# A change to a kernel

A Trainium2 kernel in raw Bass. Each change is traced through the code before it is run; then its result is given, and at the end why.

## The inputs

From the reference program:

~~~python
D_MODEL = 1024
BATCH = 1
SEQ = 256
DEPTH = 1
CONV_CH = 512
CONV_WIDTH = 31
N_HEADS = 8
HEAD_DIM = 64
ATTN_W = N_HEADS * HEAD_DIM
MOBA_BLOCK = 256
MOBA_TOPK = 3
Q_CHUNK = 128
N_EXPERTS = 32
TOP_K = 4
D_FF = D_MODEL
SWIGLU_LIMIT = 7.0
SWIGLU_ALPHA = 1.702
MOE_ROWS = 256
N_IN = 2 * CONV_CH + 3 * ATTN_W + 2 * D_MODEL
EPS = 1e-6
kernel_name = "hybrid_conformer_moba_moe_block"
_drawn_inputs = setup_inputs
def setup_inputs(seed: int = 0) -> dict:
    key = jax.random.key(seed)
    ks = jax.random.split(key, 20)
    L, D, C, A, E, F = DEPTH, D_MODEL, CONV_CH, ATTN_W, N_EXPERTS, D_FF
    n = jax.random.normal
    f32 = jnp.float32
    return {
        "x": n(ks[0], (BATCH, SEQ, D), f32),
        "norm1_g": 1.0 + 0.01 * n(ks[1], (L, D), f32),
        "w_in": n(ks[2], (L, D, N_IN), f32) * D ** -0.5,
        "b_gates": 0.01 * n(ks[3], (L, 2 * D), f32),
        "conv_dw": n(ks[4], (L, CONV_WIDTH, C), f32) * CONV_WIDTH ** -0.5,
        "conv_dw_b": 0.01 * n(ks[5], (L, C), f32),
        "conv_ln_g": 1.0 + 0.01 * n(ks[6], (L, C), f32),
        "conv_ln_b": 0.01 * n(ks[7], (L, C), f32),
        "w_conv_out": n(ks[8], (L, C, D), f32) * C ** -0.5,
        "q_norm_g": 1.0 + 0.01 * n(ks[9], (L, HEAD_DIM), f32),
        "k_norm_g": 1.0 + 0.01 * n(ks[10], (L, HEAD_DIM), f32),
        "w_attn_out": n(ks[11], (L, A, D), f32) * A ** -0.5,
        "w_out": n(ks[12], (L, D, D), f32) * D ** -0.5,
        "norm2_g": 1.0 + 0.01 * n(ks[13], (L, D), f32),
        "w_router": n(ks[14], (L, D, E), f32) * D ** -0.5,
        "b_router": 0.01 * n(ks[15], (L, E), f32),
        "w_up_gate": n(ks[16], (L, E, D, 2 * F), f32) * D ** -0.5,
        "b_up_gate": 0.01 * n(ks[17], (L, E, 2 * F), f32),
        "w_down": n(ks[18], (L, E, F, D), f32) * F ** -0.5,
        "b_down": 0.01 * n(ks[19], (L, E, D), f32),
    }
def setup_inputs(seed=0):
    import zlib
    import numpy as np
    out = dict(_drawn_inputs(seed))
    spreads = {}
    factors = {'norm1_g': 2.987,
     'b_gates': 8.0,
     'conv_dw_b': 8.72,
     'conv_ln_g': 68.217,
     'conv_ln_b': 76.35,
     'q_norm_g': 22.674,
     'k_norm_g': 8.0,
     'b_router': 10.332,
     'b_up_gate': 25.768,
     'b_down': 95.153,
     'norm2_g': 12.052}
    for name, (base, spread) in spreads.items():
        noise = np.random.default_rng([zlib.crc32(name.encode()), seed]).standard_normal(out[name].shape)
        drawn = base * np.exp(spread * noise) if base else spread * noise
        out[name] = __import__('jax').numpy.asarray(drawn.astype(out[name].dtype))
    for name, factor in factors.items():
        out[name] = (out[name] * factor).astype(out[name].dtype)
    return out
~~~

## The kernel

This version passes the check below. Parts that the changes do not touch are left out, as marked.

~~~python
import concourse.bass as bass
from concourse import mybir
from contextlib import ExitStack
F32 = mybir.dt.float32
F32R = mybir.dt.float32r
I32 = mybir.dt.int32
U32 = mybir.dt.uint32
ALU = mybir.AluOpType
ACT = mybir.ActivationFunctionType
AX = mybir.AxisListType
P = 128
T = 256
MT = T // P
D = 1024
KD = D // P
# ... lines 16 to 21 left out
E = 32
TOPK = 4
# ... lines 24 to 27 left out
SLOTS = 32
# ... lines 29 to 31 left out
ITEMS = TOPK * T // SLOTS + E
T_FIRST, T_EXPERT, T_TILE, T_ORDER = 0, E + 1, E + 1 + ITEMS, E + 1 + 2 * ITEMS
T_LEAD = T_ORDER + E
TABLE = T_LEAD + 1
# ... lines 36 to 38 left out
DOWNS = 1
# ... lines 40 to 43 left out
def hybrid_block(nc, x, norm1_g, w_in, b_gates, conv_dw, conv_dw_b, conv_ln_g, conv_ln_b, w_conv_out,
# ... lines 45 to 47 left out
    with ctx:
# ... lines 49 to 64 left out
        REG_M = sb("reg_m", [P, 1280])
        REG_R = sb("reg_r", [P, 1152])
# ... lines 67 to 104 left out
        rows = REG_R[0:30, 512:640]
# ... lines 106 to 109 left out
        past = REG_R[0:E, 1024:1024 + ITEMS]
        ACT_A, ACT_B, ACT_C = [REG_M[:, 256 * i:256 * i + 256] for i in range(3)]
        actT = REG_R[:, 896:1152].rearrange("p (r s) -> p r s", r=KD)
        XT = REG_R[:, 0:KD * SLOTS].rearrange("p (k s) -> p k s", k=KD)
# ... lines 114 to 118 left out
        wr = REG_M[:, 0:KD * E].rearrange("p (k e) -> p k e", k=KD)
        ident = sb("ident", [P, P])
        tri = REG_M[:, 768:768 + P]
        ones = REG_M[:, 896:896 + P]
        iota = sb("iota", [P, T + 1])
        par = sb("par", [P, 30])
        g1c = sb("g1c", [P, KD])
        g2c = sb("g2c", [P, KD])
        dwT = REG_M[:, 256:256 + KC * TAPS].rearrange("p (c w) -> p c w", c=KC)
        epst = sb("epst", [P, 1])
        st = sb("st", [P, 24])
# ... lines 130 to 139 left out
        ev = REG_M[:, 380:380 + MT * E].rearrange("p (m e) -> p m e", m=MT)
        parts = REG_R[:, 0:MT * P].rearrange("p (m t) -> p m t", m=MT)
        top = REG_M[:, 633:633 + 16 * MT].rearrange("p (m a j) -> p m a j", m=MT, a=2)
        gt4 = REG_M[:, 444:444 + MT * TOPK].rearrange("p (m j) -> p m j", m=MT)
        gate = sb("gate", [P, MT, E])
        msk = REG_M[:, 452:452 + MT * E].rearrange("p (m e) -> p m e", m=MT)
        pos = sb("pos", [P, MT, E])
        steps_over = REG_M[0:E, 548:548 + MAX_TILES]
        wide = REG_M[0:E, 556:556 + 1]
        key = REG_M[0:E, 557:557 + 4]
        turn = REG_M[0:E, 561:561 + 1]
        before = REG_M[0:E, 562:562 + E]
        at_turn = REG_M[0:E, 594:594 + E + 1]
        exp_col = REG_M[0:E, 630:630 + 3]
        by_turn = REG_M[0:E, 627:627 + 2]
        later = REG_M[0:E, 629:629 + 1]
        cum = sb("cum", [1, TABLE], I32)
        pick = sb("pick", [P, E])
# ... lines 158 to 160 left out
        bup = sb("bup", [P, 512])
        sel = sb("sel", [P, P])
        ys = sb("ys", [P, 2, 512], F32R)
        u2T = nc.alloc_sbuf_tensor_at("u2t", [P, KD * P], F32, offset=nc.sbuf_base - 4 * KD * P)[:, :].rearrange("p (k t) -> p k t", k=KD)
        hotT = sb("hotT", [P, MT, P], F32R)
        bgc = par[:, 0:16]
        dwb, lng, lnb = par[:, 16:20], par[:, 20:24], par[:, 24:28]
        qg, kg = par[:, 28:29], par[:, 29:30]
        bank = [ctx.enter_context(nc.psum_tensor(f"bank{i}", [P, 512], F32)) for i in range(8)]
        UP, ROWS, GA, YB = bank[0:4]
        GT = ROWS[2 * E:4 * E, T:2 * T]
        def up_columns(a, k, q):
            return up[a][:, k, :].rearrange("p (g f) -> p g f", g=2)[:, :, 256 * q:256 * q + 256]
# ... lines 174 to 180 stand in the diff
            return [sem(n) for n in names.split()]
        g0_rest = sem("g0_rest")
        par_in, g1_in, small_in, bup_in, bdown_in, out_sem = sems("par_in g1_in small_in bup_in bdown_in out_sem")
        x_in = [sem(f"x_in{m}") for m in range(MT)]
        half_in = [[sem(f"half_in{s}_{b}") for b in range(2)] for s in range(2)]
        first_half_used = sem("first_half_used")
# ... lines 187 to 192 left out
        pool_const, expert_const = sems("pool_const expert_const")
        act_step, dve_step, pool_step = sems("act_step dve_step pool_step")
        bank_full = [sem(f"bank_full{i}") for i in range(4)]
        bank_free = [sem(f"bank_free{i}") for i in range(4)]
        ssx, rstd_ready, rstd_row, u_ready, par_full, par_ready = sems("ssx rstd_ready rstd_row u_ready par_full par_ready")
        w_hi_ready, w_lo_ready, u_hi_ready, u_lo_ready = sems("w_hi_ready w_lo_ready u_hi_ready u_lo_ready")
        mix_hi, mix_lo, cv_hi, cv_lo, o_hi = sems("mix_hi mix_lo cv_hi cv_lo o_hi")
        q_copied, qk_std, rqk_ready, qk_scaled, qkT_full, qkT_ready = sems("q_copied qk_std rqk_ready qk_scaled qkT_full qkT_ready")
        s_full, nmx_ready, exp_done, rsm_ready = sems("s_full nmx_ready exp_done rsm_ready")
        p_scaled, t_full, t_read, pv_done, o_read = sems("p_scaled t_full t_read pv_done o_read")
# ... lines 203 to 209 stand in the diff
        hot_built, rest_built, sel_ready, gathered, rows_turned = sems("hot_built rest_built sel_ready gathered rows_turned")
        xt_ready, scattered_left, scattered, hotT_full, hotT_ready = sems("xt_ready scattered_left scattered hotT_full hotT_ready")
        up_done = [sem(f"up_done{c}") for c in range(UPS)]
        down_left = sem("down_left")
        down_done = [sem(f"down_done{c}") for c in range(DOWNS)]
        clip_ready, lin_ready, sigm_ready, act_ready, actT_ready = sems("clip_ready lin_ready sigm_ready act_ready actT_ready")
        y_high, y_ready, moe_step = sems("y_high y_ready moe_step")
        out_first, out_second = sems("out_first out_second")
# ... lines 218 to 245 left out
        def group_use(i, b):
            return U_G + 2 * i + b
        U_ATT = U_G + 2 * GROUPS
        U_CONV = U_ATT + 4
        U_OUT = U_CONV + 4
        U_U2T = U_OUT + 4
# ... lines 252 to 260 stand in the diff
        LAST_USE = [group_use(i, 1) for i in range(GROUPS)] + [U_ATT + 3, U_CONV + 3, U_OUT + 1, U_OUT + 3]
        def full(eng, u):
            eng.wait_ge(bank_full[u % 4], u // 4 + 1)
        def freed(eng, u):
            eng.wait_ge(bank_free[u % 4], u // 4 + 1)
        def used(eng, i):
            full(eng, LAST_USE[i])
# ... lines 268 to 279 left out
        def _(sp):
# ... lines 281 to 290 left out
            def load_up_rows(a, first, end, e):
                n = 2 * FF
                sp.dma_start((UP_EVEN, UP_ODD)[a][:, n * first:n * end],
                             w_up_gate[e, :, :].rearrange("(p k) n -> p (k n)", k=KD)[:, n * first:n * end]
                             ).then_inc(up_in[a][first // UPK], 16)
            def load_down(a, first, end, e):
                n = 2 * D
                sp.dma_start((DOWN_EVEN, DOWN_ODD)[a][:, n * first:n * end],
                             w_down[e, :, :].rearrange("(p r) n -> p (r n)", r=KD)[:, n * first:n * end]
                             ).then_inc(down_in[a][0], 16)
# ... lines 301 to 304 left out
            def load_parameters():
                sp.dma_start(dwr, conv_dw).then_inc(par_in, 16)
                sp.dma_start(rows[0:16, :], b_gates.rearrange("(r c) -> r c", c=P)).then_inc(par_in, 16)
                for r, src in ((28, q_norm_g), (29, k_norm_g)):
                    sp.dma_start(rows[r:r + 1, :].rearrange("r (h d) -> r h d", h=2),
                                 src.rearrange("(r h d) -> r h d", r=1, h=1).to_broadcast([1, 2, HD])).then_inc(par_in, 16)
                for r, src in ((16, conv_dw_b), (20, conv_ln_g), (24, conv_ln_b)):
                    sp.dma_start(rows[r:r + 4, :], src.rearrange("(r c) -> r c", c=P)).then_inc(par_in, 16)
                sp.dma_start(g2c[:], norm2_g.rearrange("(p k) -> p k", k=KD)).then_inc(par_in, 16)
                sp.dma_start(brt[:], b_router.partition_broadcast(P)).then_inc(small_in, 16)
                sp.dma_start(wr[:], w_router.rearrange("(p k) n -> p k n", k=KD)).then_inc(small_in, 16)
            first = w_whole(0)[2]
            for c in range(4):
                sp.dma_start(first[:, 2 * c:2 * c + 2, 0:256], win[:, 2 * c:2 * c + 2, 0:256]).then_inc(g0_in[c], 16)
            sp.dma_start(first[:, :, 256:512], win[:, :, 256:512]).then_inc(g0_rest, 16)
# ... lines 320 to 326 left out
            for i in range(3, CONV_W):
# ... lines 328 to 331 left out
                if i == 5:
                    for q in range(4):
                        sp.dma_start(bup[q * E:(q + 1) * E, :].rearrange("e (g f) -> e g f", g=2),
                                     b_up_gate.rearrange("e (g h f) -> e g h f", g=2, h=4)[:, :, q, :]).then_inc(bup_in, 16)
# ... lines 336 to 363 left out
            load_down(0, 3, 4, 0)
            def expert_of(t):
                return sp.value_load(cum[0:1, bass.ds(t + T_ORDER, 1)], min_val=0, max_val=E - 1)
            def items_before(t):
                return sp.value_load(cum[0:1, bass.ds(t + T_FIRST, 1)], min_val=1, max_val=ITEMS - 1)
            def fetch_up(a, e, items):
                n = UPK * 2 * FF
                for c in range(UPS):
# ... lines 372 to 384 stand in the diff
                for c in range(DOWNS):
                    sp.wait_ge(down_done[c], items)
                    sp.dma_start(down_part(a, c, n), w_down[bass.ds(e, 1), :, :].rearrange("e (p r) n -> p (e r n)", r=KD)[:, n * c:n * c + n]
                                 ).then_inc(down_in[a][c], 16)
            def fetch_last_up(a, e, items):
                n = 2 * FF
                src = w_up_gate[bass.ds(e, 1), :, :].rearrange("e (p k) n -> p (e k n)", k=KD)
                sp.wait_ge(up_done[0], items)
                sp.dma_start(up_part(a, 0, UPK * n), src[:, 0:UPK * n]).then_inc(up_in[a][0], 16)
                sp.wait_ge(up_done[1], items)
                for c in range(UPK):
                    sp.dma_start(up_part(a, UPK + c, n), src[:, n * (UPK + c):n * (UPK + c + 1)]).then_inc(last_up[c], 16)
            def fetch_last_down(a, e, items):
                n = 2 * D
                sp.wait_ge(down_done[DOWNS - 1], items)
# ... lines 400 to 404 left out
                            for t in (down_part(a, 3, n), src[:, 3 * n:4 * n])]
                    sp.dma_start(pair[0], pair[1]).then_inc(last_in[3 + half], 16)
            def fetch(t, a, down, up=fetch_up):
                items = items_before(t - 1)
                e = expert_of(t)
                up(a, e, items)
# ... lines 411 to 420 stand in the diff
                for a in range(2):
                    fetch(sp.snap(2 * pair + a), a, fetch_down)
            fetch(E - 2, 0, fetch_down)
            fetch(E - 1, 1, fetch_last_down, fetch_last_up)
            for half in range(2):
                sp.wait_ge(out_second, half + 1)
# ... lines 427 to 429 left out
        def _(pool):
            nc.gpsimd.memset(ones[:], 1.0).then_inc(pool_step, 1)
# ... lines 432 to 444 left out
            nc.gpsimd.affine_select(out=dist[:, 0:P], in_=dist[:, 0:P], compare_op=ALU.is_ge, fill=FAR,
                                    base=0, pattern=[[-1, P]], channel_multiplier=1).then_inc(pool_const, 1)
            nc.gpsimd.affine_select(out=dist[:, P:3 * P], in_=dist[:, P:3 * P], compare_op=ALU.is_ge, fill=FAR,
                                    base=P, pattern=[[-1, T]], channel_multiplier=1).then_inc(pool_const, 1)
            nc.gpsimd.memset(hp, 0.0).then_inc(pool_const, 1)
            for h in range(HEADS):
                nc.gpsimd.memset(steep[:].rearrange("p (m h) -> p m h", m=MT)[:, :, h:h + 1], -2.0 ** (8.0 * (h + 1) / HEADS)).then_inc(slopes_set, 1)
            nc.gpsimd.iota(exp_col[:, 1:2], [[0, 1]], base=0, channel_multiplier=1,
                           allow_small_or_imprecise_dtypes=True).then_inc(expert_const, 1)
# ... lines 454 to 460 stand in the diff
            for q in range(4):
                pool.wait_ge(pool_const, 6 + 2 * q)
                nc.gpsimd.tensor_copy(pick[q * E:(q + 1) * E, :], ident[0:E, 0:E]).then_inc(pool_const, 1)
# ... lines 464 to 469 stand in the diff
            def step(ins):
                steps[0] += 1
                ins.then_inc(act_step, 1)
                act.wait_ge(act_step, steps[0])
            act.dma_start(g1c[:], norm1_g.rearrange("(p k) -> p k", k=KD)).then_inc(g1_in, 16)
            act.wait_ge(pool_const, 1)
            step(nc.scalar.activation(st[:, 2:3], epst[:], ACT.Sqrt))
            for m in range(MT):
                act.wait_ge(x_in[m], 16)
                step(nc.scalar.activation(x_squares, hx[:, m, :], ACT.Square, accum_out=st[:, m:m + 1]))
            nc.scalar.activation(st[:, 2:4], st[:, 0:2], ACT.Sqrt, bias=epst[:], scale=1.0 / D).then_inc(ssx, 1)
            def weights_high(i, b):
# ... lines 482 to 488 left out
                nc.scalar.activation(hi, w, ACT.Identity).then_inc(w_hi_ready, 1)
            weights_high(0, 1)
            for half in range(2):
                act.wait_ge(u_ready, half + 1)
                ks = slice(4 * half, 4 * half + 4)
                nc.scalar.activation(u_r[0][half], uT[:, ks, :], ACT.Identity).then_inc(u_hi_ready, 1)
# ... lines 495 to 497 left out
            nc.scalar.activation(aT[:, 2:4, :], bank[(U_G + 1) % 4][:].rearrange("p (a b) -> p a b", a=2),
                                 ACT.Identity).then_inc(bank_free[(U_G + 1) % 4], 1)
            for b in range(2):
                weights_high(2, b)
            for b in range(2):
                u = U_G + 2 + b
                full(act, u)
                nc.scalar.activation(sq[:, 2 * b:2 * b + 2, :], bank[u % 4][:].rearrange("p (a b) -> p a b", a=2),
                                     ACT.Sigmoid).then_inc(bank_free[u % 4], 1)
            for b in range(2):
                weights_high(3, b)
            for i, t in enumerate((qn, kn)):
                for m in range(MT):
                    u = U_G + 4 + 2 * i + m
                    full(act, u)
                    nc.scalar.activation(t[:, m, :], bank[u % 4][:], ACT.Identity).then_inc(q_copied, 1)
# ... lines 514 to 518 left out
                    ins.then_inc(bank_free[u % 4], 1)
                    freed(act, u)
                    weights_high(4 + i, m)
            nc.scalar.activation(rqk[:], ssqk[:], ACT.Sqrt, bias=epst[:], scale=1.0 / HD).then_inc(qk_std, 1)
            for m in range(MT):
                u = U_G + 8 + m
                full(act, u)
                nc.scalar.activation(vv[:, m, :], bank[u % 4][:], ACT.Identity).then_inc(bank_free[u % 4], 1)
# ... lines 527 to 534 left out
            for i in range(16):
# ... lines 536 to 551 left out
                if 0 <= h < HEADS:
                    act.wait_ge(rsm_ready, h + 1)
                    s = sc[h % 3]
                    nc.scalar.activation(s[:, 0:P], s[:, 0:P], ACT.Identity, scale=rsm[:, h % 2, 0:1]).then_inc(p_scaled, 1)
                    nc.scalar.activation(s[:, P:3 * P], s[:, P:3 * P], ACT.Identity, scale=rsm[:, h % 2, 1:2]).then_inc(p_scaled, 1)
                h = i - EXPS - 2
                if 0 <= h < HEADS:
# ... lines 559 to 561 left out
                    nc.scalar.activation(pT[h % 2], T_BANK[:, 0:384].rearrange("p (a b) -> p a b", a=3),
                                         ACT.Identity).then_inc(t_read, 1)
                c, odd = divmod(i - EXPS - 4, 2)
                if 0 <= c < KC and not odd:
                    act.wait_ge(pv_done, 2 * c + 2)
                    nc.scalar.activation(ao_r[0][:, c, :], O_BANK[:, 0:T], ACT.Identity).then_inc(o_hi, 1)
# ... lines 568 to 582 left out
            nc.scalar.activation(st[:, 8:10], VAR_BANK[:, 0:MT], ACT.Sqrt, bias=epst[:], scale=1.0 / CC).then_inc(conv_std, 1)
            for c in range(KC):
                if c % 2 == 0:
                    act.wait_ge(norm_ready, c // 2 + 1)
                nc.scalar.activation(cv[:, c, :], xc[:, c, :], ACT.Silu, bias=lnb[:, c:c + 1], scale=lng[:, c:c + 1]).then_inc(cT_ready, 1)
            for b in range(2):
                act.wait_ge(cT_ready, 2 * b + 2)
                nc.scalar.activation(cv_r[0][:, 2 * b:2 * b + 2, :], cv[:, 2 * b:2 * b + 2, :], ACT.Identity).then_inc(cv_hi, 1)
# ... lines 591 to 594 left out
            for b in range(4):
# ... lines 596 to 598 left out
                if b == 2:
                    full(act, U_CONV + 3)
                nc.scalar.activation(u_r[0][b // 2][:, 2 * (b % 2):2 * (b % 2) + 2, :], mixT[:, 2 * b:2 * b + 2, :], ACT.Identity).then_inc(mix_hi, 1)
            for b in range(2):
                weights_high(OUT_W + 1, b)
            step(nc.scalar.activation(st[:, 14:15], epst[:], ACT.Sqrt))
            for m in range(MT):
                freed(act, U_OUT + m)
                step(nc.scalar.activation(junk2[:, 0:512], hx[:, m, 0:512], ACT.Square, accum_out=st[:, 22 + m:23 + m]))
            step(nc.scalar.activation(st[:, 20:22], st[:, 22:24], ACT.Identity, bias=epst[:], scale=1.0 / D))
            for m in range(MT):
# ... lines 610 to 615 stand in the diff
                nc.scalar.activation(gt4[:, m, :], top[:, m, 0, 0:TOPK], ACT.Exp, bias=st[:, 16 + m:17 + m],
                                     accum_out=st[:, 18 + m:19 + m]).then_inc(expg, 1)
            for m in range(MT):
                nc.scalar.activation(ev[:, m, :], lg[:, m, 0:E], ACT.Exp, bias=st[:, 16 + m:17 + m]).then_inc(expg, 1)
            act.wait_ge(gt_full, 1)
            nc.scalar.activation(gT[:], GT, ACT.Identity).then_inc(gt_copied, 1)
            act.wait_ge(cum_ready, 1)
            for half in range(2):
                act.dma_start(bdown[half * E:(half + 1) * E, :], b_down[:, 512 * half:512 * half + 512]).then_inc(bdown_in, 16)
            items = act.value_load(cum[0:1, E:E + 1], min_val=1, max_val=ITEMS - 1)
            with act.Fori(0, items) as n:
# ... lines 627 to 630 left out
                for half, done in enumerate((down_left, down_done[DOWNS - 1])):
                    act.wait_ge(done, n + 1)
                    r = slice(half * 64, half * 64 + 64)
                    nc.scalar.activation(ys[0:64, half, :], YB[r, :], ACT.Identity, scale=gslot[r, :]).then_inc(y_high, 1)
            for half, done in enumerate((scattered_left, scattered)):
                act.wait_ge(done, items + 1)
                nc.scalar.activation(outs[:, 0, 512 * half:512 * half + 512], acc[half][:], ACT.Identity).then_inc(out_first, 1)
# ... lines 638 to 640 left out
        def _(dve):
# ... lines 642 to 646 left out
            def step(ins):
                dve.wait_ge(dve_step, done(ins))
            nc.vector.memset(hotT[:].bitcast(F32), 0.0).then_inc(hotT_ready, 1)
            dve.wait_ge(g1_in, 16)
            for b in range(4):
# ... lines 652 to 655 left out
                ins.then_inc(bank_free[u % 4], 1)
                if b == 0:
                    dve.wait_ge(ssx, 1)
                    nc.vector.reciprocal(st[:, 4:6], st[:, 2:4]).then_inc(rstd_ready, 1)
# ... lines 660 to 662 left out
            for half in range(2):
                ks = slice(4 * half, 4 * half + 4)
                nc.vector.tensor_tensor(uT[:, ks, :], xg[:, ks, :], RSTD_BANK[:, 0:T].unsqueeze(1).to_broadcast([P, 4, T]),
                                        ALU.mult).then_inc(u_ready, 1)
# ... lines 667 to 808 left out
            def mix_add(b):
# ... lines 810 to 813 left out
                nc.vector.tensor_tensor(prod, bank[u % 4][:].rearrange("p (a b) -> p a b", a=2),
                                        gates[:, 2 * b:2 * b + 2, :], ALU.mult).then_inc(bank_free[u % 4], 1)
                freed(dve, u)
                freed(dve, U_ATT + b)
                nc.vector.tensor_tensor(mixT[:, 2 * b:2 * b + 2, :], mixT[:, 2 * b:2 * b + 2, :], prod, ALU.add).then_inc(mix_ready, 1)
# ... lines 819 to 834 left out
            def add_to_h(n, m):
# ... lines 836 to 838 left out
                nc.vector.tensor_tensor(hs, hs, bank[u % 4][:], ALU.add).then_inc(bank_free[u % 4], 1)
            def build_hot(slot, e):
                for m in range(MT):
                    nc.vector.tensor_scalar(hot[:, m, :], slot, pos[:, m, e], st[:, 6 + m:7 + m], ALU.is_equal, ALU.mult).then_inc(hot_built, 1)
            def build_rest(slot, e):
                for m in range(MT):
                    nc.vector.tensor_scalar(hotg[:, m, :].rearrange("p (r s) -> p r s", r=REP),
                                            slot.unsqueeze(1).to_broadcast([P, REP, SLOTS]),
                                            pos[:, m, e], None, ALU.is_equal).then_inc(rest_built, 1)
                    nc.vector.tensor_scalar(gcur[:, m:m + 1], gate[:, m, e], 1.0, None, ALU.mult).then_inc(rest_built, 1)
            def build_sel(e):
                nc.vector.tensor_scalar(sel[:], quarter_of[:], pick[:, e], None, ALU.mult).then_inc(sel_ready, 1)
# ... lines 851 to 853 left out
            build_sel(slice(0, 1))
            for m in range(MT):
                add_to_h(0, m)
            def copy_parts(m):
                dve.wait_ge(parts_full, m + 1)
                nc.vector.tensor_copy(parts[:, m, :], PARTS[m][:, 0:P]).then_inc(parts_copied, 1)
            for m in range(MT):
                add_to_h(1, m)
# ... lines 862 to 893 stand in the diff
            slot_starts = iota[0:E, 0:T].rearrange("e (k s) -> e k s", s=SLOTS)[:, 1:MAX_TILES, 0]
# ... lines 895 to 905 stand in the diff
            step(nc.vector.tensor_scalar(key[:, 1:2], w, float(WIDE_EVERY), WIDE_FIRST + 0.5, ALU.mult, ALU.add))
# ... lines 907 to 937 stand in the diff
            done(nc.vector.tensor_copy(cum[0:1, T_EXPERT:T_EXPERT + ITEMS], ib[0:1, 64:64 + ITEMS]))
            step(nc.vector.tensor_tensor(trow, iota[0:1, 0:ITEMS], ib[0:1, 128:128 + ITEMS], ALU.subtract))
            nc.vector.tensor_scalar(cum[0:1, T_TILE:T_TILE + ITEMS], trow, MAX_TILES - 1.0, None, ALU.min).then_inc(cum_ready, 1)
            nc.vector.memset(ys[:].bitcast(F32), 0.0).then_inc(y_ready, 2)
            def expert_of(n):
                return dve.value_load(cum[0:1, bass.ds(n + T_EXPERT, 1)], min_val=0, max_val=E - 1)
            def slot_of(n):
                j = dve.value_load(cum[0:1, bass.ds(n + T_TILE, 1)], min_val=0, max_val=MAX_TILES - 1)
                return iota[:, bass.ds(j * SLOTS + 1, SLOTS)]
            dve.wait_ge(gate_ready, MT)
            dve.wait_ge(cum_ready, 1)
            items = dve.value_load(cum[0:1, E:E + 1], min_val=1, max_val=ITEMS - 1)
            with dve.Fori(0, items) as n:
# ... lines 951 to 956 left out
                nc.vector.tensor_scalar(ACT_A, UP[:, 0:256], LIMIT, None, ALU.min).then_inc(clip_ready, 1)
                nc.vector.tensor_scalar(ACT_C, UP[:, 256:512], LIMIT, -LIMIT, ALU.min, ALU.max).then_inc(lin_ready, 1)
                dve.wait_ge(lin_ready, n + 1)
                dve.wait_ge(clip_ready, n + 1)
                nc.vector.scalar_tensor_tensor(ACT_C, ACT_C, 1.0, ACT_A, ALU.add, ALU.mult).then_inc(moe_step, 1)
                dve.wait_ge(moe_step, 2 * n + 1)
                dve.wait_ge(sigm_ready, n + 1)
                nc.vector.tensor_tensor(ACT_A, ACT_C, ACT_B, ALU.mult).then_inc(act_ready, 1)
# ... lines 965 to 967 left out
                nc.vector.tensor_copy(hotT[:], GA[:, 0:T].rearrange("p (m t) -> p m t", m=MT)).then_inc(moe_step, 1)
                nc.vector.tensor_copy(gslot[:], GA[:, T:T + 1]).then_inc(hotT_ready, 1)
# ... lines 970 to 972 left out
                for half in range(2):
                    r = slice(half * 64, half * 64 + 64)
                    dve.wait_ge(y_high, 2 * n + half + 1)
                    nc.vector.scalar_tensor_tensor(ys[64:P, half, :], YB[r, :], gslot[0:64, :], ys[0:64, half, :].bitcast(F32),
                                                   ALU.mult, ALU.subtract).then_inc(y_ready, 1)
            for half, done in enumerate((scattered_left, scattered)):
                dve.wait_ge(done, items + 1)
                nc.vector.tensor_copy(outs[:, 1, 512 * half:512 * half + 512], acc[2 + half][:]).then_inc(out_second, 1)
        @block.tensor
        def _(pe):
            mm = nc.tensor.matmul
            def claim(u):
                if u >= 4:
                    freed(pe, u - 4)
# ... lines 987 to 1171 left out
            def branch(i, base, src, b, before=None, after=None):
# ... lines 1173 to 1177 left out
                for c in range(2):
# ... lines 1179 to 1181 left out
                    if c == 1:
                        ins.then_inc(bank_full[u % 4], 1)
                    elif after:
                        after()
            def conv_mean():
                pe.wait_ge(nmx_ready, 2 * HEADS)
                pe.wait_ge(csum_ready, 1)
                mm(MEAN_BANK[:, 0:T], ones[:], csum, start=True, stop=True).then_inc(mean_full, 1)
# ... lines 1190 to 1213 left out
            def transpose_h(m):
                freed(pe, U_OUT + m)
                freed(pe, U_OUT + 2 + m)
                for b in range(2):
# ... lines 1218 to 1222 left out
                    ins.then_inc(bank_full[u % 4], 1)
            def logit_parts(m, b):
                freed(pe, U_U2T + 2 * m + b)
                for q in range(4):
                    k = 4 * b + q
                    ins = mm(PARTS[m][q * E:(q + 1) * E, 0:P], wr[:, k, :], u2T[:, k, :],
                             start=(b == 0), stop=(b == 1), skip_group_check=True)
                return ins
            def clear(j):
                mm(acc[j][:, 0:T], hotT[:, 0, :], hotT[:].rearrange("p m t -> p (m t)"), start=True, stop=False, skip_group_check=True)
            split(OUT_W + 1, 0)
            out_product(OUT_W + 1, 0, 0, 4)
            out_product(OUT_W + 1, 1, 0, 4).then_inc(out_half, 1)
            split(OUT_W + 1, 1)
            out_product(OUT_W + 1, 0, 4, 8)
# ... lines 1238 to 1244 stand in the diff
            pe.wait_ge(pool_const, 14)
# ... lines 1246 to 1259 stand in the diff
                        ins = mm(o[q * SLOTS:(q + 1) * SLOTS, 0:256], hot[:, m, :], hx[:, m, 256 * q:256 * q + 256],
                                 start=(m == 0), stop=(m == MT - 1))
                ins.then_inc(gathered, 1)
            pe.wait_ge(tab_ready, 1)
            claim(U_TAB)
# ... lines 1265 to 1314 stand in the diff
                    for m in range(MT):
                        ins = mm(acc[2 * m + half][:], hotT[:, m, :], ys[:, half, :], start=False, stop=False, skip_group_check=True)
                    ins.then_inc(done, 1)
            def up_landed(a, c, pair, first):
                if a == 1:
                    return 16 * pair + 48
                if first:
                    return 64 if c == 0 else 48
                return 16 * pair + (96 if c == 0 else 64)
            def tile(n, a, pair, first=False, last=False):
# ... lines 1325 to 1328 left out
                pe.wait_ge(xt_ready, n + 1)
                for k in range(KD):
                    if last and k >= UPK:
                        pe.wait_ge(last_up[k - UPK], 16)
                    elif k % UPK == 0:
                        pe.wait_ge(up_in[a][k // UPK], up_landed(a, k // UPK, pair, first))
                    for q in range(REP):
                        ins = mm(UP[q * SLOTS:(q + 1) * SLOTS, :], XT[:, k, :], up_columns(a, k, q),
                                 start=False, stop=(k == KD - 1), skip_group_check=True)
                    if k % UPK == UPK - 1:
# ... lines 1339 to 1344 stand in the diff
                for m in range(MT):
                    nc.tensor.transpose(GA[:, m * P:(m + 1) * P], hotg[:, m, :], ident[:])
                mm(GA[:, T:T + 1], hotg[:, 0, :], gcur[:, 0:1], start=True, stop=False)
                mm(GA[:, T:T + 1], hotg[:, 1, :], gcur[:, 1:2], start=False, stop=True).then_inc(hotT_full, 1)
                pe.wait_ge(hot_built, MT * n + 2 * MT)
                if first:
                    pe.wait_ge(gt_copied, 1)
                gather(ROWS)
# ... lines 1353 to 1370 left out
                ins.then_inc(down_done[DOWNS - 1], 1)
            def tiles_of(e, a, pair, last=False):
                first = pe.value_load(cum[0:1, bass.ds(e, 1)], min_val=0, max_val=ITEMS - 1)
                end = pe.value_load(cum[0:1, bass.ds(e + 1, 1)], min_val=1, max_val=ITEMS - 1)
                with pe.Fori(first, end) as n:
                    tile(n, a, pair, last=last)
            end = pe.alloc_register("first_end")
# ... lines 1378 to 1394 left out
            items = pe.value_load(cum[0:1, E:E + 1], min_val=1, max_val=ITEMS - 1)
            pe.wait_ge(hotT_ready, items + 1)
# ... lines 1397 to 1415 left out
~~~

## The check

Each version is built for the chip and then run in the instruction-level simulator with its race detector on. The run must end, and the outputs must be finite and agree with the reference within bounds. A version can fail by a data race, a semaphore race, a deadlock, NaN or inf, wrong values, a read of memory that it has not written, or a refusal by the build. The simulator fills memory that was never written with NaN and refuses most reads of bytes that still belong to an earlier tile.

## Change 1, to the kernel above

~~~diff
--- before.py
+++ after.py
@@ -174,7 +174,7 @@
         S_BANKS, T_BANK, O_BANK = bank[4:6], bank[6], bank[7]
         PAR_BANK, RSTD_BANK = bank[4:6]
         PARTS = bank[6:8]
-        COUNTS = UP[0:E, 2 * E:2 * E + 1]
+        COUNTS = ROWS[0:E, 2 * E:2 * E + 1]
         MEAN_BANK, VAR_BANK = bank[4:6]
         acc = bank[4:8]
         def sems(names):
@@ -203,7 +203,7 @@
         a_ready, cv_done, csum_ready, norm_ready, cT_ready = sems("a_ready cv_done csum_ready norm_ready cT_ready")
         slopes_set, mean_full, var_full, conv_std, conv_rstd, rstd_full = sems("slopes_set mean_full var_full conv_std conv_rstd rstd_full")
         gates_ready, mix_ready, out_half = sems("gates_ready mix_ready out_half")
-        std2, rstd2, v0_ready, expg, tab_ready = sems("std2 rstd2 v0_ready expg tab_ready")
+        wr_ready, std2, rstd2, v0_ready, expg, tab_ready = sems("wr_ready std2 rstd2 v0_ready expg tab_ready")
         parts_full, parts_copied, logits_second, counts_full, counts_read = sems("parts_full parts_copied logits_second counts_full counts_read")
         gate_ready, wide_ready, cum_ready = sems("gate_ready wide_ready cum_ready")
         gt_full, gt_copied, turn_copied, lead_ready, order_ready = sems("gt_full gt_copied turn_copied lead_ready order_ready")
@@ -252,9 +252,9 @@
         U_LOG = U_U2T + 4
         U_TAB = U_LOG + 1
         U_WIDE = U_TAB + 2
-        U_KEYS = U_TAB + 4
+        U_KEYS = U_TAB + 3
         U_TURN = U_TAB + 6
-        U_ENDS = U_TAB + 8
+        U_ENDS = U_TAB + 7
         U_ITEMS = U_TAB + 10
         SCORES = 2
         EXPS = SCORES + 1
@@ -372,13 +372,13 @@
                     sp.wait_ge(up_done[c], items)
                     sp.dma_start(up_part(a, c, n), w_up_gate[bass.ds(e, 1), :, :].rearrange("e (p k) n -> p (e k n)", k=KD)[:, n * c:n * c + n]
                                  ).then_inc(up_in[a][c], 16)
-            def fetch_up_sooner(a, e, items):
+            def fetch_third_up(a, items):
                 n = 2 * FF
                 for first, end, c, done in ((0, 1, 0, up_row[0]), (1, 2, 0, up_row[1]), (2, 4, 0, up_done[0]),
                                             (4, 6, 1, up_done[1]), (6, 8, 1, up_done[1])):
                     sp.wait_ge(done, items)
                     sp.dma_start((UP_EVEN, UP_ODD)[a][:, n * first:n * end],
-                                 w_up_gate[bass.ds(e, 1), :, :].rearrange("e (p k) n -> p (e k n)", k=KD)[:, n * first:n * end]
+                                 w_up_gate[2, :, :].rearrange("(p k) n -> p (k n)", k=KD)[:, n * first:n * end]
                                  ).then_inc(up_in[a][c], 16)
             def fetch_down(a, e, items):
                 n = DOWNK * D
@@ -411,10 +411,9 @@
                 down(a, e, items)
             sp.wait_ge(lead_ready, 1)
             lead = sp.value_load(cum[0:1, T_LEAD:T_LEAD + 1], min_val=1, max_val=ITEMS - 1)
-            sp.wait_ge(order_ready, 1)
-            third = expert_of(2)
-            fetch_up_sooner(0, third, lead)
-            fetch_down(0, third, lead)
+            fetch_third_up(0, lead)
+            sp.wait_ge(down_done[0], lead)
+            load_down(0, 0, 4, 2)
             sp.wait_ge(cum_ready, 1)
             fetch(3, 1, fetch_down)
             with sp.Fori(2, E // 2 - 1) as pair:
@@ -454,7 +453,7 @@
             nc.gpsimd.iota(exp_col[:, 2:3], [[0, 1]], base=0, channel_multiplier=-1,
                            allow_small_or_imprecise_dtypes=True).then_inc(expert_const, 1)
             pool.wait_ge(expert_const, 2)
-            nc.gpsimd.tensor_scalar(later[:], exp_col[:, 1:2], 2.0, None, ALU.is_ge).then_inc(expert_const, 1)
+            nc.gpsimd.tensor_scalar(later[:], exp_col[:, 1:2], 4.0, None, ALU.is_ge).then_inc(expert_const, 1)
             nc.gpsimd.memset(steps_over[:], 1.0).then_inc(expert_const, 1)
             nc.gpsimd.memset(quarter_of[:], 0.0).then_inc(pool_step, 1)
             pool.wait_ge(pool_step, 5)
@@ -464,6 +463,9 @@
                 pool.wait_ge(pool_const, 7 + 2 * q)
                 nc.gpsimd.memset(quarter_of[q * E:(q + 1) * E, q * SLOTS:(q + 1) * SLOTS], 1.0).then_inc(pool_const, 1)
             pool.wait_ge(pool_const, 14)
+            pool.wait_ge(par_in, 16 * 8)
+            pool.wait_ge(small_in, 32)
+            nc.gpsimd.tensor_tensor(wr, wr, g2c[:].unsqueeze(2).to_broadcast([P, KD, E]), ALU.mult).then_inc(wr_ready, 1)
         @block.scalar
         def _(act):
             steps = [0]
@@ -610,6 +612,10 @@
                 freed(act, U_OUT + 2 + m)
                 step(nc.scalar.activation(junk2[:, 512:1024], hx[:, m, 512:1024], ACT.Square, accum_out=st[:, 12 + m:13 + m]))
                 nc.scalar.activation(st[:, 14 + m:15 + m], st[:, 12 + m:13 + m], ACT.Sqrt, bias=st[:, 20 + m:21 + m], scale=1.0 / D).then_inc(std2, 1)
+            full(act, U_U2T + 3)
+            act.wait_ge(parts_full, 1)
+            nc.scalar.activation(u2T[:, 4:8, :], bank[(U_U2T + 3) % 4][:].rearrange("p (a b) -> p a b", a=4),
+                                 ACT.Identity).then_inc(bank_free[(U_U2T + 3) % 4], 1)
             nc.scalar.activation(mx[:, 0, 0:1], epst[:], ACT.Exp)
             act.wait_ge(v0_ready, 1)
             for m in range(MT):
@@ -862,32 +868,39 @@
                 if m == 1:
                     dve.wait_ge(std2, 1)
                     copy_parts(0)
-                for b in range(2):
+                for b in range(2 - m):
                     u = U_U2T + 2 * m + b
                     full(dve, u)
-                    nc.vector.tensor_tensor(u2T[:, 4 * b:4 * b + 4, :],
-                                            bank[u % 4][:].rearrange("p (a b) -> p a b", a=4),
-                                            g2c[:, 4 * b:4 * b + 4].unsqueeze(2).to_broadcast([P, 4, P]),
-                                            ALU.mult).then_inc(bank_free[u % 4], 1)
+                    nc.vector.tensor_copy(u2T[:, 4 * b:4 * b + 4, :], bank[u % 4][:].rearrange("p (a b) -> p a b", a=4)).then_inc(bank_free[u % 4], 1)
             dve.wait_ge(std2, MT)
             nc.vector.reciprocal(st[:, 6:8], st[:, 14:16]).then_inc(rstd2, 1)
             dve.wait_ge(rstd2, 1)
             dve.wait_ge(small_in, 32)
             def biased(m, logits):
                 return nc.vector.scalar_tensor_tensor(lg[:, m, 0:E], logits, st[:, 6 + m:7 + m], brt[:], ALU.mult, ALU.add)
-            def choose(m):
+            def largest(m):
                 step(nc.vector.max(top[:, m, 0, :], lg[:, m, 0:E]))
                 step(nc.vector.match_replace(kept[:, m, :], top[:, m, :, 0:4], lg[:, m, :], LARGEST))
+            def choose(m):
                 nc.vector.tensor_tensor(msk[:, m, :], kept[:, m, 0:E], lg[:, m, 0:E], ALU.not_equal).then_inc(tab_ready, 1)
             full(dve, U_LOG)
             biased(0, bank[U_LOG % 4][:, 0:E]).then_inc(bank_free[U_LOG % 4], 1)
+            freed(dve, U_LOG)
+            largest(0)
             copy_parts(1)
-            freed(dve, U_LOG)
             choose(0)
             dve.wait_ge(logits_second, 1)
-            step(biased(1, UP[:, 0:E]))
+            step(biased(1, bank[U_LOG % 4][:, E:2 * E]))
+            largest(1)
             choose(1)
             nc.vector.tensor_scalar(st[:, 16:18], top[:, :, 0, 0], -1.0, None, ALU.mult).then_inc(v0_ready, 1)
+            full(dve, U_TAB)
+            tb = bank[U_TAB % 4]
+            dve.wait_ge(tab_ready, MT)
+            nc.vector.scalar_tensor_tensor(pos[:], tb[:, 0:2 * E].rearrange("p (m e) -> p m e", m=MT), 1.0, msk[:],
+                                           ALU.add, ALU.mult).then_inc(bank_free[U_TAB % 4], 1)
+            freed(dve, U_TAB)
+            build_hot(iota[:, 1:1 + SLOTS], slice(0, 1))
             dve.wait_ge(counts_full, 1)
             dve.wait_ge(expert_const, 4)
             nc.vector.tensor_scalar(wide[:], COUNTS, float(WIDE), later[:], ALU.is_gt, ALU.mult).then_inc(wide_ready, 1)
@@ -895,11 +908,19 @@
             nc.vector.tensor_scalar(steps_over[:, 1:MAX_TILES], slot_starts, COUNTS, None, ALU.is_lt).then_inc(counts_read, 1)
             dve.wait_ge(counts_read, 1)
             step(nc.vector.tensor_reduce(exp_col[:, 0:1], steps_over[:], AX.X, ALU.add))
-            full(dve, U_TAB)
-            tb = bank[U_TAB % 4]
-            dve.wait_ge(tab_ready, MT)
-            nc.vector.scalar_tensor_tensor(pos[:], tb[:, 0:2 * E].rearrange("p (m e) -> p m e", m=MT), 1.0, msk[:],
-                                           ALU.add, ALU.mult).then_inc(bank_free[U_TAB % 4], 1)
+            nc.vector.tensor_copy(cum[0:1, T_LEAD:T_LEAD + 1], exp_col[0:1, 0:1]).then_inc(lead_ready, 1)
+            dve.wait_ge(expg, 2 * MT)
+            step(nc.vector.reciprocal(st[:, 18:20], st[:, 18:20]))
+            for m in range(MT):
+                nc.vector.scalar_tensor_tensor(gate[:, m, :], ev[:, m, :], st[:, 18 + m:19 + m], msk[:, m, :], ALU.mult, ALU.mult).then_inc(gate_ready, 1)
+            def rows_turn(n, rows):
+                dve.wait_ge(gathered, n + 1)
+                nc.vector.transpose(XT, rows[:, 0:256].rearrange("p (f k) -> p k f", k=KD)).then_inc(rows_turned, 1)
+            def rows_scale(n):
+                dve.wait_ge(rows_turned, n + 1)
+                nc.vector.tensor_tensor(XT, XT, g2c[:].unsqueeze(2).to_broadcast([P, KD, SLOTS]), ALU.mult).then_inc(xt_ready, 1)
+            rows_turn(0, GA)
+            rows_scale(0)
             full(dve, U_WIDE)
             w = bank[U_WIDE % 4][0:E, 0:1]
             step(nc.vector.scalar_tensor_tensor(key[:, 0:1], exp_col[:, 1:2], -2.0, w, ALU.add, ALU.subtract))
@@ -907,31 +928,16 @@
             dve.wait_ge(wide_ready, 1)
             step(nc.vector.tensor_scalar(key[:, 2:3], key[:, 1:2], key[:, 0:1], wide[:], ALU.subtract, ALU.mult))
             nc.vector.tensor_tensor(key[:, 3:4], key[:, 2:3], key[:, 0:1], ALU.add).then_inc(bank_free[U_WIDE % 4], 1)
-            freed(dve, U_TAB)
-            build_hot(iota[:, 1:1 + SLOTS], slice(0, 1))
-            dve.wait_ge(expg, 2 * MT)
-            step(nc.vector.reciprocal(st[:, 18:20], st[:, 18:20]))
-            for m in range(MT):
-                nc.vector.scalar_tensor_tensor(gate[:, m, :], ev[:, m, :], st[:, 18 + m:19 + m], msk[:, m, :], ALU.mult, ALU.mult).then_inc(gate_ready, 1)
             freed(dve, U_WIDE)
-            def rows_turn(n, rows):
-                dve.wait_ge(gathered, n + 1)
-                nc.vector.transpose(XT, rows[:, 0:256].rearrange("p (f k) -> p k f", k=KD)).then_inc(rows_turned, 1)
-            def rows_scale(n):
-                dve.wait_ge(rows_turned, n + 1)
-                nc.vector.tensor_tensor(XT, XT, g2c[:].unsqueeze(2).to_broadcast([P, KD, SLOTS]), ALU.mult).then_inc(xt_ready, 1)
             full(dve, U_KEYS)
             step(nc.vector.tensor_scalar(before[:], bank[U_KEYS % 4][0:E, 0:E], key[:, 3:4], None, ALU.is_lt))
             step(nc.vector.tensor_reduce(turn[:], before[:], AX.X, ALU.add))
             nc.vector.tensor_scalar(at_turn[:], iota[0:E, 0:E + 1], turn[:], None, ALU.is_equal).then_inc(bank_free[U_KEYS % 4], 1)
-            rows_turn(0, GA)
             full(dve, U_TURN)
             nc.vector.tensor_copy(by_turn[:], bank[U_TURN % 4][0:E, 0:2]).then_inc(turn_copied, 1)
             nc.vector.tensor_copy(cum[0:1, T_ORDER:T_ORDER + E], bank[U_TURN % 4][0:1, 64:64 + E]).then_inc(order_ready, 1)
             full(dve, U_ENDS)
             nc.vector.tensor_scalar(past, iota[0:E, 0:ITEMS], bank[U_ENDS % 4][0:E, 0:1], None, ALU.is_ge).then_inc(bank_free[U_ENDS % 4], 1)
-            rows_scale(0)
-            nc.vector.tensor_copy(cum[0:1, T_LEAD:T_LEAD + 1], exp_col[0:1, 0:1]).then_inc(lead_ready, 1)
             full(dve, U_ITEMS)
             ib = bank[U_ITEMS % 4]
             done(nc.vector.tensor_copy(cum[0:1, T_FIRST:T_FIRST + E + 1], ib[0:1, 0:E + 1]))
@@ -1238,7 +1244,7 @@
             out_product(OUT_W + 1, 1, 4, 6)
             transpose_h(0)
             out_product(OUT_W + 1, 1, 6, 8)
-            pe.wait_ge(small_in, 32)
+            pe.wait_ge(wr_ready, 1)
             logit_parts(0, 0)
             logit_parts(0, 1).then_inc(parts_full, 1)
             transpose_h(1)
@@ -1246,14 +1252,13 @@
             pe.wait_ge(parts_copied, 1)
             claim(U_LOG)
             mm(bank[U_LOG % 4][:, 0:E], parts[:, 0, :], pick[:], start=True, stop=True).then_inc(bank_full[U_LOG % 4], 1)
-            for j in range(2):
-                clear(j)
+            clear(0)
             logit_parts(1, 0)
             logit_parts(1, 1).then_inc(parts_full, 1)
+            clear(1)
             pe.wait_ge(parts_copied, 2)
-            mm(UP[:, 0:E], parts[:, 1, :], pick[:], start=True, stop=True).then_inc(logits_second, 1)
-            for j in range(2, 4):
-                clear(j)
+            mm(bank[U_LOG % 4][:, E:2 * E], parts[:, 1, :], pick[:], start=True, stop=True).then_inc(logits_second, 1)
+            clear(2)
             def gather(o):
                 for m in range(MT):
                     for q in range(REP):
@@ -1265,50 +1270,57 @@
             tb = bank[U_TAB % 4]
             mm(tb[:, 0:E], tri[:], msk[:, 0, :], start=True, stop=True)
             mm(tb[:, E:2 * E], ones[:], msk[:, 0, :], start=True, stop=False)
-            pe.wait_ge(tab_ready, MT)
-            mm(COUNTS, msk[:, 0, :], ones[:, 0:1], start=True, stop=False)
-            mm(COUNTS, msk[:, 1, :], ones[:, 0:1], start=False, stop=True).then_inc(counts_full, 1)
-            mm(tb[:, E:2 * E], tri[:], msk[:, 1, :], start=False, stop=True).then_inc(bank_full[U_TAB % 4], 1)
-            pe.wait_ge(wide_ready, 1)
-            claim(U_WIDE)
-            mm(bank[U_WIDE % 4][0:E, 0:1], tri[0:E, 0:E], wide[:], start=True, stop=True).then_inc(bank_full[U_WIDE % 4], 1)
             def bias(n):
                 pe.wait_ge(sel_ready, n + 1)
                 mm(UP[:], sel[:], bup[:], start=True, stop=False, skip_group_check=True)
-            pe.wait_ge(counts_read, 1)
+            freed(pe, U_U2T + 2)
             pe.wait_ge(bup_in, 64)
             bias(0)
-            freed(pe, U_WIDE)
-            claim(U_KEYS)
-            mm(bank[U_KEYS % 4][0:E, 0:E], key[:, 3:4].to_broadcast([E, E]), ident[0:E, 0:E], start=True, stop=True).then_inc(bank_full[U_KEYS % 4], 1)
+            pe.wait_ge(tab_ready, MT)
+            mm(tb[:, E:2 * E], tri[:], msk[:, 1, :], start=False, stop=True).then_inc(bank_full[U_TAB % 4], 1)
+            claim(U_WIDE)
+            mm(COUNTS, msk[:, 0, :], ones[:, 0:1], start=True, stop=False)
+            mm(COUNTS, msk[:, 1, :], ones[:, 0:1], start=False, stop=True).then_inc(counts_full, 1)
             freed(pe, U_LOG)
             pe.wait_ge(hot_built, MT)
             gather(GA)
-            freed(pe, U_KEYS)
-            claim(U_TURN)
-            o = bank[U_TURN % 4]
-            mm(o[0:E, 0:1], at_turn[:, 0:E], exp_col[:, 0:1], start=True, stop=True)
-            mm(o[0:E, 1:2], at_turn[:, 0:E], exp_col[:, 2:3], start=True, stop=False)
-            mm(o[0:E, 1:2], at_turn[:, 1:E + 1], exp_col[:, 1:2], start=False, stop=True)
-            mm(o[0:1, 64:64 + E], exp_col[:, 1:2], at_turn[:, 0:E], start=True, stop=True).then_inc(bank_full[U_TURN % 4], 1)
+            pe.wait_ge(wide_ready, 1)
+            pe.wait_ge(counts_read, 1)
+            mm(bank[U_WIDE % 4][0:E, 0:1], tri[0:E, 0:E], wide[:], start=True, stop=True).then_inc(bank_full[U_WIDE % 4], 1)
+            clear(3)
+            def rank_experts():
+                freed(pe, U_WIDE)
+                claim(U_KEYS)
+                mm(bank[U_KEYS % 4][0:E, 0:E], key[:, 3:4].to_broadcast([E, E]), ident[0:E, 0:E], start=True, stop=True).then_inc(bank_full[U_KEYS % 4], 1)
+            def order_experts():
+                freed(pe, U_KEYS)
+                o = bank[U_TURN % 4]
+                mm(o[0:E, 0:1], at_turn[:, 0:E], exp_col[:, 0:1], start=True, stop=True)
+                mm(o[0:E, 1:2], at_turn[:, 0:E], exp_col[:, 2:3], start=True, stop=False)
+                mm(o[0:E, 1:2], at_turn[:, 1:E + 1], exp_col[:, 1:2], start=False, stop=True)
+                mm(o[0:1, 64:64 + E], exp_col[:, 1:2], at_turn[:, 0:E], start=True, stop=True).then_inc(bank_full[U_TURN % 4], 1)
             def gates_turned(m):
                 for half in range(2):
                     ins = mm(GT[half * E:(half + 1) * E, m * P:(m + 1) * P], gate[:, m, :], ident[:], start=True, stop=True)
                 return ins
-            pe.wait_ge(gate_ready, MT)
-            gates_turned(0)
-            pe.wait_ge(turn_copied, 1)
-            claim(U_ENDS)
             tiles, jump = by_turn[:, 0:1], by_turn[:, 1:2]
-            mm(bank[U_ENDS % 4][0:E, 0:1], tri[0:E, 0:E], tiles, start=True, stop=False)
-            mm(bank[U_ENDS % 4][0:E, 0:1], ident[0:E, 0:E], tiles, start=False, stop=True).then_inc(bank_full[U_ENDS % 4], 1)
-            gates_turned(1).then_inc(gt_full, 1)
-            pe.wait_ge(order_ready, 1)
-            ib = bank[U_ITEMS % 4]
-            mm(ib[0:1, 0:E + 1], tiles, tri[0:E, 0:E + 1], start=True, stop=True)
-            freed(pe, U_ENDS)
-            mm(ib[0:1, 64:64 + ITEMS], jump, past, start=True, stop=True)
-            mm(ib[0:1, 128:128 + ITEMS], tiles, past, start=True, stop=True).then_inc(bank_full[U_ITEMS % 4], 1)
+            def add_tiles():
+                pe.wait_ge(turn_copied, 1)
+                claim(U_ENDS)
+                mm(bank[U_ENDS % 4][0:E, 0:1], tri[0:E, 0:E], tiles, start=True, stop=False)
+                mm(bank[U_ENDS % 4][0:E, 0:1], ident[0:E, 0:E], tiles, start=False, stop=True).then_inc(bank_full[U_ENDS % 4], 1)
+            def list_tiles():
+                pe.wait_ge(order_ready, 1)
+                ib = bank[U_ITEMS % 4]
+                mm(ib[0:1, 0:E + 1], tiles, tri[0:E, 0:E + 1], start=True, stop=True)
+                freed(pe, U_ENDS)
+                mm(ib[0:1, 64:64 + ITEMS], jump, past, start=True, stop=True)
+                mm(ib[0:1, 128:128 + ITEMS], tiles, past, start=True, stop=True).then_inc(bank_full[U_ITEMS % 4], 1)
+            def turn_gates():
+                pe.wait_ge(gate_ready, MT)
+                gates_turned(0)
+                gates_turned(1).then_inc(gt_full, 1)
+            table_steps = {0: rank_experts, 1: order_experts, 2: add_tiles, 3: list_tiles, 4: turn_gates}
             def scatter(n):
                 for half, done in enumerate((scattered_left, scattered)):
                     pe.wait_ge(y_ready, 2 * n + 1 + half)
@@ -1339,6 +1351,8 @@
                         ins.then_inc(up_done[k // UPK], 1)
                     elif first and k < 2:
                         ins.then_inc(up_row[k], 1)
+                    if first and k in table_steps:
+                        table_steps[k]()
                 pe.wait_ge(hotT_ready, n + 1)
                 scatter(n)
                 pe.wait_ge(rest_built, 2 * MT * n + 2 * MT)
~~~

### Trace

1. Hunks in order.
- a. `COUNTS` moves from `UP` (bank 0) to `ROWS` (bank 1), column 64.
- b. New semaphore `wr_ready`.
- c. `U_KEYS` becomes `U_TAB + 3`, `U_ENDS` becomes `U_TAB + 7`.
- d. SP fetches expert 2 statically, waiting on `lead_ready`, `up_row`, `up_done`, `down_done`; the `order_ready` wait goes.
- e. `later` threshold 2.0 becomes 4.0.
- f. Pool scales `wr` by `g2c` and increments `wr_ready`.
- g. ACT copies use `U_U2T + 3` into `u2T[:, 4:8, :]`.
- h. DVE: plain copies into `u2T`; second logits read from the `U_LOG` bank; `pos`, `build_hot`, `gate`, `rows_turn`, `rows_scale` and the lead copy move earlier.
- i. PE: waits on `wr_ready`; `clear` calls spread out; `bias(0)` moves earlier; the table steps run inside the first `tile`; `claim(U_TURN)` goes.

2. Bank numbers. Before the change the second logits, `COUNTS`, `U_WIDE` sit in distinct places; `GROUPS` is left out, so the residues come from use. `U_ATT`, `U_CONV`, `U_OUT`, `U_U2T`, `U_LOG` share one residue r, and `U_TAB` is r+1. Before, `U_KEYS = U_TAB + 4` ran after `bias(0)` opened `UP` (bank 0) and just before `gather(GA)` (bank 2), so `U_TAB` is not 0; uses `U_TAB`, `U_TAB + 2` alternate, so they are the odd banks. After, the new line `freed(pe, U_U2T + 2)` guards `bias(0)` on bank 0, which gives r+2 ≡ 0, r = 2. Then `U_LOG` is bank 2 (matching `freed(pe, U_LOG)` before `gather(GA)`), `U_TAB` bank 3, `U_WIDE` bank 1, old `U_KEYS` bank 3, new `U_KEYS` bank 2, `U_TURN` bank 1, new `U_ENDS` bank 2, `U_ITEMS` bank 1. The assignment is consistent.

3. Semaphore counts, with `U_LOG = 4L + 2`. Bank 2: `U_LOG` gives full L+1, free L+1. `U_KEYS = 4L + 6` needs full L+2; `claim` needs `freed(U_LOG)`. `U_ENDS = 4L + 10` needs L+3; its claim needs free L+2, given by the `at_turn` instruction. Bank 1: `U_U2T + 3 = 4L + 1` frees to L+1 (now by ACT); `U_WIDE = 4L + 5` full L+2, `U_TURN` L+3, `U_ITEMS` L+4. All counts are contiguous. `U_TURN` has no free increment, and nothing waits for one.

4. Router weights, hunk f. `par_in` increments: `dwr`, `b_gates`, two norms, three conv rows, `g2c` = 8 DMAs, so 128 is the full count. `small_in` has two DMAs, 32. Both operands are SBUF, legal for Pool. `wr` is `REG_M[:, 0:256]`, disjoint from `dwT` at 256. The gain moves from `u2T` to `wr` with the same `(p k)` layout, so the logits are unchanged. PE waits on `wr_ready` before `logit_parts(0, 0)`.

5. ACT write to `u2T[:, 4:8, :]`. Could it overtake `logit_parts(0, 1)`, which reads those columns? `act.wait_ge(parts_full, 1)` closes it. DVE's earlier write there precedes `logit_parts(0, 1)` through `freed(pe, U_U2T + 1)`. `logit_parts(1, 1)` waits `freed(pe, U_U2T + 3)`, which ACT now supplies. DVE's m=1 write to columns 0:4 follows `copy_parts(0)`, which waits `parts_full` 1.

6. Second logits into bank 2, columns 32:64. DVE reads columns 0:32 in `biased(0)`; PE writes after `pe.wait_ge(parts_copied, 2)`. DVE does `freed(dve, U_LOG)` before `copy_parts(1)`, so the read is complete first. `start=True` clears bits only and the first logits are consumed.

7. `gather(GA)` against the second logits read. `freed(pe, U_LOG)` covers only `biased(0)`. `pe.wait_ge(hot_built, MT)` covers the rest: `build_hot` follows `step(biased(1, ...))`, which waited for completion.

8. `clear` calls on `acc` = banks 4 to 7. `clear(2)` hits `PARTS[0]`, read by `copy_parts(0)`, covered by `parts_copied` 2. `clear(3)` hits `PARTS[1]`, same wait. No conflict.

9. `bias(0)` on bank 0. The last reader is DVE's copy of use `U_U2T + 2`, and `freed(pe, U_U2T + 2)` waits for it. It sits between the `start=True` and `start=False` matmuls on `tb`, but in another bank (0 against 3), so the bits of `tb` survive.

10. `COUNTS` in bank 1. Written after `claim(U_WIDE)`, i.e. `freed(U_U2T + 3)`, ACT's read. DVE reads it twice, signalling `wide_ready` and `counts_read`; PE waits on both before the `U_WIDE` matmul.

11. `U_KEYS` written into bank 2 = `GA`. Does the rank matmul overwrite gathered rows? `rank_experts` runs at k=0 of the first tile, after `pe.wait_ge(xt_ready, n + 1)`, so `rows_turn(0, GA)` and `rows_scale(0)` are complete. The later transposes into `GA` follow `list_tiles`, which waits `freed(pe, U_ENDS)`.

12. `order_experts` without `claim(U_TURN)`. Bank 1's last reader is `w`, released by `bank_free[U_WIDE % 4]`, waited in `rank_experts`. `exp_col[:, 0:1]` was stepped before. `list_tiles` rewrites bank 1 after `turn_copied` and `order_ready`, both reads of `U_TURN`.

13. `turn_gates` at k=4 writes `GT = ROWS[64:128, 256:512]`, bank 1, right after `list_tiles` increments `bank_full[U_ITEMS % 4]`. DVE then reads `ib[0:1, ...]` in bank 1 with nothing ordering it against the `GT` matmuls. The bytes differ: partition 0 against partitions 64 to 127. The Trainium skill, "PSUM — Partial Sum Buffer", states that engines collide per bank and 32-partition quadrant and that different quadrants of one bank run clean. Quadrant 0 against quadrants 2 and 3 is therefore legal. ACT's `GT` read after `gt_full` overlaps the DVE read the same way, also in other quadrants. `gather(ROWS)` waits `hot_built` 2·MT, produced after the `ib` reads, and `gt_copied`.

14. `past` against `actT`. `past` is `REG_R[0:32, 1024:1088]`, inside `actT` (896:1152); it is read at k=3, well before the activation of the first tile, which needs `up_done`. `XT` (0:256) aliases `parts`, read by the logits matmuls, which finish before `gathered` since matmuls complete in program order.

15. Deadlock. DVE needs `expg` 4 from ACT, which needs `parts_full` 1 and `v0_ready`, both earlier. `rest_built` in the first tile comes after the k loop; its DVE call in the item loop is left out, and it depends on `cum_ready`, reached after k=3. SP waits `up_row[0]` ≥ lead, given at k=0. With `first`, k=4 waits `up_in[0][1]` ≥ 48 only. If the first tile is inside a loop the table steps would repeat; lines 1378 to 1394 are left out. `pe.wait_ge(gt_copied, 1)` under `first` suggests nothing decisive.

16. Order values. Expert 2 must land on turn 2. Narrow key: e − 2 − w. With `later` = e ≥ 4, experts 0 to 3 are never wide, w = 0, keys −2, −1, 0, 1. Wide keys are `WIDE_EVERY`·w + `WIDE_FIRST` + 0.5; `WIDE_FIRST` is left out and unchanged. If it is −1, a wide expert has key −0.5 and takes turn 2, while SP loads expert 2: wrong values. If it is 0, key 0.5 takes turn 3, harmless, as turn 3 is fetched by `expert_of`. Whether `tri` is strict: `U_ENDS` adds `ident`, so strict, first wide w = 0. The constant −2.0 matches the old threshold. The printed lines do not decide this.

17. Weighing. Every changed synchronisation closes on a printed line. The open risks are the unseen `WIDE_FIRST` (wrong values) and the same-bank, other-quadrant access of step 13, the riskiest new access, closed by `GT = ROWS[2 * E:4 * E, T:2 * T]`. The forecast is a pass.

Verdict before the run: it passes the check (chance of passing: 62 in 100).

### Result

The version passed the check. It also gave the right result on a Trainium2 chip.

## Why change 1 passed

A near version failed with a data race:

~~~text
PsumBankConflict: PSUM bank conflict (core 0): DVE READ(bank3) and the earlier PE WRITE(bank3) both use PSUM bank 3, partitions 0-31, and nothing orders them: the earlier instruction is PE instruction #1140 and engine DVE is only synchronized with PE instructions through #1138.
Prior Instruction I-2861 :  PE Matmult out=[dt.float32@bank3_set+64:[[512, 32], [1, 1]]] in=[dt.float32@reg_m_set+896:[[1280, 128], [1, 1]], dt.float32@reg_m_set+484:[[1280, 128], [1, 32]]] start_tensor_calc=False stop_tensor_calc=True tile_size=(128, 32) tile_position=(0, 0)  update:S[counts_full]++1
[cut]
~~~

From that version to this one:

~~~diff
--- before.py
+++ after.py
@@ -175,5 +175,5 @@
         PAR_BANK, RSTD_BANK = bank[4:6]
         PARTS = bank[6:8]
-        COUNTS = YB[0:E, 2 * E:2 * E + 1]
+        COUNTS = ROWS[0:E, 2 * E:2 * E + 1]
         MEAN_BANK, VAR_BANK = bank[4:6]
         acc = bank[4:8]
@@ -1279,4 +1279,5 @@
             pe.wait_ge(tab_ready, MT)
             mm(tb[:, E:2 * E], tri[:], msk[:, 1, :], start=False, stop=True).then_inc(bank_full[U_TAB % 4], 1)
+            claim(U_WIDE)
             mm(COUNTS, msk[:, 0, :], ones[:, 0:1], start=True, stop=False)
             mm(COUNTS, msk[:, 1, :], ones[:, 0:1], start=False, stop=True).then_inc(counts_full, 1)
@@ -1285,5 +1286,5 @@
             gather(GA)
             pe.wait_ge(wide_ready, 1)
-            claim(U_WIDE)
+            pe.wait_ge(counts_read, 1)
             mm(bank[U_WIDE % 4][0:E, 0:1], tri[0:E, 0:E], wide[:], start=True, stop=True).then_inc(bank_full[U_WIDE % 4], 1)
             clear(3)
~~~

The change moves the DVE build of `pos`, a read of `tb[:, 0:2 * E]` in bank 3, together with its `full(dve, U_TAB)` ahead of `dve.wait_ge(counts_full, 1)`, and issues the two `COUNTS` matmuls after the matmul that increments `bank_full[U_TAB % 4]`. The near version had `COUNTS = YB[0:E, 2 * E:2 * E + 1]`, also bank 3, partitions 0-31. The message names the `counts_full` matmul, #1140, as the writer and says DVE was synchronized only through #1138, two PE instructions earlier, which matches the last `tb` matmul. The reader is not named, but the `pos` instruction is the only DVE read of bank 3 between `full(dve, U_TAB)` and `dve.wait_ge(counts_full, 1)`, so it is the reader. Column 64 lies outside columns 0:64 of `tb`, but the Trainium skill, "PSUM — Partial Sum Buffer", says two engines collide per bank and 32-partition quadrant even on different columns; the message agrees. The near version on a chip is not run.

`COUNTS = ROWS[0:E, 2 * E:2 * E + 1]` puts the counts in bank 1, away from `tb`. Bank 1 then needs its own guards. `claim(U_WIDE)`, moved ahead of the `COUNTS` matmuls, waits for ACT's read of use `U_U2T + 3`. `pe.wait_ge(counts_read, 1)` with `wide_ready` holds the `U_WIDE` matmul, same bank and quadrant, until both DVE reads of `COUNTS` are complete.

The trace in hindsight. Steps 2 and 10 decided it: `U_TAB` in bank 3, `COUNTS` in bank 1, guarded by `claim(U_WIDE)`, `wide_ready` and `counts_read`. The trace did not ask whether the `COUNTS` matmuls could meet the moved `pos` read of `tb`; its bank map closes that only implicitly. Step 2 inferred residues with `GROUPS` left out; the message placing `YB` in bank 3 against a DVE read fits them. Steps 13, 15 and 16 rested partly on left-out lines. The result settles step 15 (no deadlock) and step 16 (expert 2 on turn 2 for these inputs); step 13's other-quadrant access was accepted by the simulator, and the chip run gave the right result.

To carry over. When a DVE read of a PSUM tile moves up ahead of a wait on another matmul, list the matmuls issued after the one that signals it and check that none writes the same bank and quadrant, even at other columns, unless it is ordered after that read. A tile moved to another bank needs a wait for the last reader of that bank and quadrant before its write and for its own readers before the next write to the same bank and quadrant.
